# A change to a kernel

A Trainium2 kernel in Tile. Each change is traced through the code before it is run; then its result is given, and at the end why.

## The inputs

From the reference program:

~~~python
D_MODEL = 1024
BATCH = 1
SEQ = 512
DEPTH = 1
D_MIX = D_MODEL
HEAD_DIM = 64
SB_HEADS = 8
SB_WIDTH = SB_HEADS * HEAD_DIM
SG_HEADS = 8
SG_WIDTH = SG_HEADS * HEAD_DIM
D_IN = 3 * SB_WIDTH + 2 * SG_WIDTH
CHUNK = 128
Q_BLOCK = 128
N_GROUPS = 4
EXPERTS_PER_GROUP = 8
TOP_K = 2
D_EXPERT = 512
EPS = 1e-6
kernel_name = "hymba_style_stickbreak_sgmlp_hiermoe"
_drawn_inputs = setup_inputs
def setup_inputs(seed: int = 0) -> dict:
    key = jax.random.key(seed)
    ks = jax.random.split(key, 20)
    f32 = jnp.float32
    nrm = lambda k, shape, s: jax.random.normal(k, shape, f32) * s
    gain = lambda k, shape: 1.0 + 0.02 * jax.random.normal(k, shape, f32)
    L, G, E = DEPTH, N_GROUPS, EXPERTS_PER_GROUP
    return {
        "x": jax.random.normal(ks[0], (BATCH, SEQ, D_MODEL), f32),
        "attn_norm_g": gain(ks[1], (L, D_MODEL)),
        "w_in": nrm(ks[2], (L, D_MODEL, D_IN), D_MODEL ** -0.5),
        "sg_norm_g": gain(ks[3], (L, SG_WIDTH)),
        "w_spatial": nrm(ks[4], (L, SG_HEADS, CHUNK, CHUNK), CHUNK ** -0.5),
        "b_spatial": gain(ks[5], (L, SG_HEADS, CHUNK)),
        "sb_out_norm_g": gain(ks[6], (L, SB_WIDTH)),
        "sg_out_norm_g": gain(ks[7], (L, SG_WIDTH)),
        "w_out": nrm(ks[8], (L, D_MIX, D_MODEL), D_MIX ** -0.5),
        "ffn_norm_g": gain(ks[9], (L, D_MODEL)),
        "w_router_group": nrm(ks[10], (L, D_MODEL, G), D_MODEL ** -0.5),
        "b_router_group": nrm(ks[11], (L, G), 0.01),
        "w_router_expert": nrm(ks[12], (L, G, D_MODEL, E), D_MODEL ** -0.5),
        "b_router_expert": nrm(ks[13], (L, G, E), 0.01),
        "w_gate": nrm(ks[14], (L, G, E, D_MODEL, D_EXPERT), D_MODEL ** -0.5),
        "w_up": nrm(ks[15], (L, G, E, D_MODEL, D_EXPERT), D_MODEL ** -0.5),
        "w_down": nrm(ks[16], (L, G, E, D_EXPERT, D_MODEL), D_EXPERT ** -0.5),
        "final_norm_g": gain(ks[17], (D_MODEL,)),
    }
def setup_inputs(seed=0):
    import zlib
    import numpy as np
    out = dict(_drawn_inputs(seed))
    spreads = {}
    factors = {'sg_norm_g': 5.018,
     'b_spatial': 3.899,
     'sb_out_norm_g': 3.166,
     'sg_out_norm_g': 4.167,
     'ffn_norm_g': 3.012,
     'b_router_group': 4.4,
     'b_router_expert': 4.963,
     'final_norm_g': 2.876}
    for name, (base, spread) in spreads.items():
        noise = np.random.default_rng([zlib.crc32(name.encode()), seed]).standard_normal(out[name].shape)
        drawn = base * np.exp(spread * noise) if base else spread * noise
        out[name] = __import__('jax').numpy.asarray(drawn.astype(out[name].dtype))
    for name, factor in factors.items():
        out[name] = (out[name] * factor).astype(out[name].dtype)
    return out
~~~

## The kernel

This version passes the check below. Parts that the changes do not touch are left out, as marked.

~~~python
from contextlib import ExitStack
import concourse.bass as bass
import concourse.tile as tile
from concourse import mybir
from concourse.masks import make_identity
from concourse._compat import with_exitstack
F32 = mybir.dt.float32
F32R = mybir.dt.float32r
BF = mybir.dt.bfloat16
I32 = mybir.dt.int32
AF = mybir.ActivationFunctionType
OP = mybir.AluOpType
AX = mybir.AxisListType
ET = mybir.EngineType
PS = bass.MemoryType.PSUM
DR = bass.MemoryType.DRAM
P = 128
T = 512
NCH = 4
D = 1024
KD = 8
NH = 8
E = 32
F = 512
EPS = 1e-6
BIG = 1.0e30
SLOTS = 96
SL0 = 48
SL2 = 64
SL1 = SLOTS - SL0
R0 = SLOTS - SL2
PAD = 4096.0
NRB = 2
BUSY = (4, 2, 2, 6)
WARM = 10
LAG = 0
LEAD = 6
LEADT = 10
RPOOL = (1, 3)
PROG = ("qA aA qB f6 aB f2 tA hA lA tB sA f4 uA f2 x IA jA HB lB f1 mA eA f3 sB uB f3 x IB jB mB eB f5 x V f1",
        "qA aA qB aB f4 tA hA lA tB sA x f6 uA f4 IA jA HB lB mA eA f2 sB uB f2 IB jB mB eB f1 x V f2",
        "qA aA qB aB f4 tA hA lA tB sA x f6 uA f4 IA jA HB lB mA eA f2 sB uB f2 IB jB mB eB f1 x V f2",
        "w8 qA aA qB aB f4 tA hA lA tB sA x f6 uA f4 IA jA HB lB mA eA f2 sB uB f2 IB jB mB eB G f2 x V")
F1 = 7
NP = 2
E0 = 0
GUU = (0, 1)
NRC = 0
NSB = 8
NYB = 3
CB = 1
EV = (0, 1)
SPL = (0, 0, 1, 1, 2, 3, 4, 5, 5, 6, 7, 8, 9, 9, 9, 9, 9, 9)
POOLP = ((0, 2), (0, 2), (0,))
@with_exitstack
def layer_kernel(ctx, tc, xr, xT, gT, w_inT, w_inR, sgg, wsT, bsp, sbg, sog, w_out, ffp, ffg, wr, br,
                 w_gate, w_up, w_down, fing, out, dbg=None):
    nc = tc.nc
    dma = nc.sync.dma_start
    def bcast(ap2d, cols):
        return bass.AP(tensor=ap2d.tensor, offset=ap2d.offset, ap=[[0, P], [1, cols]])
    per = ctx.enter_context(tc.tile_pool(name="per", bufs=1))
    split = ctx.enter_context(tc.tile_pool(name="split", bufs=NSB))
    splits = [split] * NSB
    ringa = ctx.enter_context(tc.tile_pool(name="ringa", bufs=2))
    dram = ctx.enter_context(tc.tile_pool(name="dram", bufs=1, space=DR))
    h = per.tile([P, NCH, D], F32, name="h")
    xn_d = dram.tile([T, D], F32, name="xn_d")
    def raw_tile(name, pool=None):
        return (pool or ringa).tile([P, 4096], F32, tag="raw", name=name)
    def next_split():
        splits.append(splits.pop(0))
        return splits[-1]
    def more_splits(n, name, at):
        pool = ctx.enter_context(tc.tile_pool(name=name, bufs=n, side="right"))
        splits[at:at] = [pool] * n
    def split_piece(src, name, pool=False, at=None, later=None):
        if at is None:
            hi, lo = (next_split().tile(list(src.shape), F32R, tag="hi", name=f"{i}_{name}") for i in ("hi", "lo"))
        else:
            hi, lo = (at[0].tile(list(src.shape), F32R, tag=t_, bufs=at[1], name=f"{t_}_{name}")
                      for t_ in ("yh", "yl"))
        nc.scalar.copy(hi, src)
        def low(*i):
            (nc.gpsimd if pool else nc.vector).tensor_tensor(lo[:, *i], src[:, *i], hi[:, *i].bitcast(F32),
                                                             op=OP.subtract)
        if later is None:
            low()
        else:
            later.append(low)
        return hi, lo
    def mm3(ps, l, r, first, last):
        (lh, ll), (rh, rl) = l, r
        nc.tensor.matmul(ps, lh, rh, start=first, stop=False)
        nc.tensor.matmul(ps, lh, rl, start=False, stop=False)
        nc.tensor.matmul(ps, ll, rh, start=False, stop=last)
    fea_s, feb_s, xtp = ExitStack(), ExitStack(), ExitStack()
    fea = fea_s.enter_context(tc.tile_pool(name="fea", bufs=1))
    fec = fea_s.enter_context(tc.tile_pool(name="fec", bufs=1))
    feb = feb_s.enter_context(tc.tile_pool(name="feb", bufs=1))
    xt = xtp.enter_context(tc.tile_pool(name="xtp", bufs=1, side="right")).tile([P, KD, T], F32, name="xt")
    gTs = per.tile([P, KD], F32, name="gTs")
    wqk = [raw_tile("wqk0").rearrange("p (b k c) -> p b k c", b=4, k=KD), None, None]
    wrow = [None, None]
    def load_wT(t_, i):
        dma(wqk[t_][:, i], w_inT[:, t_ * 4 + i])
    begin = ExitStack()
    begin.enter_context(tc.manual_schedule())
    def load_wR(i):
        wrow[i] = raw_tile(f"wr{i}").rearrange("p (k c) -> p k c", k=KD)
        for k in range(0, KD, 2):
            dma(wrow[i][:, k:k + 2], w_inR[:, i, k:k + 2])
    dma(gTs, gT)
    for k in range(KD):
        if k % 2 == 0:
            for i in range(2):
                dma(wqk[0][:, i, k:k + 2], w_inT[:, i, k:k + 2])
        dma(xt[:, k], xT[:, k])
    load_wR(0)
    for c in range(NCH):
        dma(h[:, c], xr[c * P:(c + 1) * P])
    load_wT(0, 2)
    load_wT(0, 3)
    nc.scalar.preload_act_table_set("natural_log_exp_and_others")
    identf = per.tile([P, P], F32, name="identf")
    make_identity(nc, identf)
    jp = feb.tile([P, P], I32, name="jp")
    nc.gpsimd.iota(jp, pattern=[[1, P]], base=0, channel_multiplier=-1)
    mhalf = per.tile([P, NCH], F32, name="mhalf")
    nc.gpsimd.memset(mhalf, -0.5)
    slotf = per.tile([P, P], F32, name="slotf")
    nc.gpsimd.iota(slotf, pattern=[[1, P]], base=0, channel_multiplier=0, allow_small_or_imprecise_dtypes=True)
    second = per.tile([P, 1], F32, name="second")
    sec = feb.tile([P, P], F32, name="sec")
    nc.gpsimd.iota(sec, pattern=[[1, SL2], [0, 2]], base=R0, channel_multiplier=0,
                   allow_small_or_imprecise_dtypes=True)
    tlocf = per.tile([P, 1], F32, name="tlocf")
    nc.gpsimd.iota(tlocf, pattern=[[0, 1]], base=0, channel_multiplier=1, allow_small_or_imprecise_dtypes=True)
    codes = per.tile([P, NCH], F32, name="codes")
    nc.gpsimd.iota(codes, pattern=[[1, NCH]], base=-32, channel_multiplier=0, allow_small_or_imprecise_dtypes=True)
    tokc = per.tile([P, NCH], F32, name="tokc")
    nc.gpsimd.iota(tokc, pattern=[[P, NCH]], base=-int(PAD), channel_multiplier=1, allow_small_or_imprecise_dtypes=True)
    desc = per.tile([P, 32], F32, name="desc")
    nc.gpsimd.iota(desc, pattern=[[-1, 32]], base=32, channel_multiplier=0, allow_small_or_imprecise_dtypes=True)
    def rsqrt(dst, ms, n, add=EPS):
        nc.vector.tensor_scalar(ms, ms, add, None, op0=OP.add)
        nc.gpsimd.tensor_tensor(dst, ms, mhalf[:, :n], op=OP.pow)
    attp, zps = ExitStack(), ExitStack()
    mp = attp.enter_context(tc.tile_pool(name="mp", bufs=2, space=PS))
    zp = zps.enter_context(tc.tile_pool(name="zp", bufs=2, space=PS))
    def busy(pool, tag, n):
        ps = pool.tile([P, 512], F32, tag=tag, name="idle")
        for _ in range(n):
            nc.tensor.matmul(ps[:, :P], identf, identf, start=True, stop=True)
    xhi = fea.tile([P, KD, T], F32R, tag="mh", name="xhi")
    xlo = fea.tile([P, KD, T], F32R, tag="ml", name="xlo")
    def split_T(t_, i, pool=False):
        return split_piece(wqk[t_][:, i], f"w{t_}_{i}", pool)
    def split_pairs(i):
        hi, lo = (next_split().tile([P, KD, P], F32R, tag="hi", name=f"{n}_w0_{i}") for n in ("hi", "lo"))
        def pair(k):
            ks, src = slice(k, k + 2), wqk[0][:, i, k:k + 2]
            nc.scalar.copy(hi[:, ks], src)
            nc.vector.tensor_tensor(lo[:, ks], src, hi[:, ks].bitcast(F32), op=OP.subtract)
        return (hi, lo), pair
    (wq0, wq0_pair), (wk0, wk0_pair) = split_pairs(0), split_pairs(1)
    busy(mp, "mm", WARM)
    zq = zp.tile([P, 3, T], F32, tag="z", name="zq")
    for k in range(KD + LAG):
        if k < KD and k % 2 == 0:
            wq0_pair(k)
            wk0_pair(k)
        if k < KD:
            nc.scalar.activation(xhi[:, k], xt[:, k], AF.Copy, scale=gTs[:, k:k + 1])
            nc.vector.scalar_tensor_tensor(xlo[:, k], xt[:, k], gTs[:, k:k + 1], xhi[:, k].bitcast(F32),
                                           op0=OP.mult, op1=OP.subtract)
            mm3(zq[:, 0], (wq0[0][:, k], wq0[1][:, k]), (xhi[:, k], xlo[:, k]), k == 0, k == KD - 1)
        if k >= LAG:
            kk = k - LAG
            mm3(zq[:, 1], (wk0[0][:, kk], wk0[1][:, kk]), (xhi[:, kk], xlo[:, kk]), kk == 0, kk == KD - 1)
    nc.vector.scalar_tensor_tensor(sec, sec, 1.0, identf, op0=OP.mult, op1=OP.mult, accum_out=second)
    nc.vector.tensor_tensor(second, second, tlocf, op=OP.subtract)
    identb = feb.tile([P, P], BF, name="identb")
    nc.vector.tensor_copy(identb, identf)
    ucum = feb.tile([P, P], F32R, name="ucum")
    nc.vector.tensor_scalar(ucum, jp, 0.0, -1.0, op0=OP.is_le, op1=OP.mult)
    mones = feb.tile([P, P], F32R, name="mones")
    nc.vector.tensor_scalar(mones, jp, 0.0, -1.0, op0=OP.mult, op1=OP.add)
    cmask = feb.tile([P, P], BF, name="cmask")
    nc.vector.tensor_scalar(cmask, jp, 0.0, -BIG, op0=OP.is_le, op1=OP.mult)
    sggs = per.tile([P, NCH], F32, name="sggs")
    sbgs = per.tile([P, NCH], F32, name="sbgs")
    sogs = per.tile([P, NCH], F32, name="sogs")
    for t_, s_ in ((sggs, sgg), (sbgs, sbg), (sogs, sog)):
        dma(t_, s_)
    ms1 = per.tile([P, NCH], F32, name="ms1")
    rs1 = per.tile([P, NCH], F32, name="rs1")
    vgn = feb.tile([P, NCH, 512], F32, name="vgn")
    uT = feb.tile([P, NCH, T], F32, name="uT")
    sbT = feb.tile([P, NCH, T], F32, name="sbT")
    rsB = feb.tile([P, T], F32, name="rsB")
    xtp.close()
    att = ExitStack()
    ap_ = att.enter_context(tc.tile_pool(name="ap", bufs=1, side="right"))
    vr = ap_.tile([P, NCH, 512], F32, name="vr")
    steps, needs, at_step = [], [], [0]
    def add_T(t_, i, evac, lead, pool=False):
        cell, base = {}, len(steps)
        needs.append((base - lead, lambda: cell.update(w=split_T(t_, i, pool))))
        def step(k):
            if k == 0:
                cell["ps"] = mp.tile([P, T], F32, tag="mm", name=f"pT{t_}_{i}")
            w, wl = cell["w"]
            mm3(cell["ps"], (w[:, k], wl[:, k]), (xhi[:, k], xlo[:, k]), k == 0, k == KD - 1)
            if k == KD - 1:
                evac(cell["ps"])
        steps.extend((step, k) for k in range(KD))
    def add_R(i, evac, order, lead, pool):
        cell, base, seen = {}, len(steps), set()
        def split_R(j):
            cell[j] = split_piece(wrow[i][:, 2 * j:2 * j + 2], f"w{i}_{j}", j in pool)
        def step(c, k):
            if k == 0:
                cell["ps", c] = mp.tile([P, 512], F32, tag="mm", name=f"pR{i}_{c}")
            ps, ts_ = cell["ps", c], slice(c * P, (c + 1) * P)
            hi, lo = cell[k // 2]
            mm3(ps, (xhi[:, k, ts_], xlo[:, k, ts_]), (hi[:, k % 2], lo[:, k % 2]), k == 0, k == KD - 1)
            if k == KD - 1:
                evac(c, ps)
        for n, (c, k) in enumerate(order):
            if k // 2 not in seen:
                seen.add(k // 2)
                needs.append((base + n - lead, lambda j=k // 2: split_R(j)))
            steps.append((step, c, k))
    def ahead_of(n):
        while needs and needs[0][0] <= at_step[0] + n:
            needs.pop(0)[1]()
    def fill(n):
        for _ in range(n):
            ahead_of(0)
            f_, *a = steps[at_step[0]]
            at_step[0] += 1
            f_(*a)
    OFF = {0: 0, 1: 512, 3: 896, 2: 1024}
    ZW = 1280
    st, QK = {}, {}
    def evac_qk(hp, nm, ps, scale):
        t = ap_.tile([P, T], F32, tag="qk", bufs=2, name=f"{nm}{hp}")
        nc.vector.scalar_tensor_tensor(t, ps, scale, rsB, op0=OP.mult, op1=OP.mult)
        evacs.append(lambda: parts_qk(hp, nm, t))
    def parts_qk(hp, nm, t):
        st_ = ap_.tile([P, 2, T], F32R, tag=nm + "s", name=f"{nm}s{hp}")
        lo = ap_.tile([P, T], F32R, tag=nm + "l", name=f"{nm}l{hp}") if nm == "q" else None
        halves = slice(0, 64), slice(64, P)
        for r in range(2):
            own, other = halves[r], halves[1 - r]
            nc.scalar.copy(st_[own, r], t[own])
            if nm == "q":
                nc.scalar.copy(st_[other, r], t[own])
            nc.vector.tensor_tensor(st_[other, r] if lo is None else lo[own], t[own], st_[own, r].bitcast(F32),
                                    op=OP.subtract)
        QK[hp, nm] = (st_, lo)
    evacs = []
    def late_evacs():
        while evacs:
            evacs.pop(0)()
    def row_scales():
        for c in range(NCH):
            if c % 2 == 0:
                nc.scalar.activation(vgn[:, 2:4].rearrange("p a b -> p (a b)"), h[:, c], AF.Square,
                                     scale=1.0 / 32.0, accum_out=ms1[:, c:c + 1])
            else:
                nc.vector.scalar_tensor_tensor(vgn[:, 0:2].rearrange("p a b -> p (a b)"), h[:, c], 1.0 / 1024.0,
                                               h[:, c], op0=OP.mult, op1=OP.mult, accum_out=ms1[:, c:c + 1])
        rsqrt(rs1, ms1, NCH)
    def row_scales_T():
        for c in range(NCH):
            nc.tensor.transpose(zq[:, 2, c * P:(c + 1) * P], rs1[:, c:c + 1].to_broadcast([P, P]), identf)
        nc.scalar.copy(rsB, zq[:, 2])
    def att_qk(hd):
        hp, r0 = hd // 2, (hd % 2) * 64
        z = zp.tile([P, 1536], F32, tag="z", name=f"z{hd}")
        (qs, ql), (ks_, _) = QK[hp, "q"], QK[hp, "k"]
        rs_ = slice(r0, r0 + 64)
        for c in range(NCH):
            zc = z[:, OFF[c]:OFF[c] + T - c * P]
            ks = slice(c * P, (c + 1) * P)
            nc.tensor.matmul(zc, ks_[:, hd % 2, ks], qs[:, hd % 2, c * P:], start=c != 3, stop=False,
                             skip_group_check=True)
            nc.tensor.matmul(zc, ks_[rs_, hd % 2, ks], ql[rs_, c * P:], start=False, stop=False,
                             skip_group_check=True)
            nc.tensor.matmul(z[:, OFF[c]:OFF[c] + P], identb, cmask, start=False, stop=True, skip_group_check=True)
        st[hd] = {"z": z, "t": ap_.tile([P, ZW], F32, tag="t", bufs=2, name=f"t{hd}")}
    def att_act(hd):
        z, t = st[hd]["z"][:, :ZW], st[hd]["t"]
        nc.scalar.activation(t, z, AF.Abs)
        nc.scalar.activation(t, t, AF.Exp, scale=-1.0)
        nc.scalar.activation(t, t, AF.Ln, bias=1.0)
    def att_s(hd):
        z, t = st[hd]["z"][:, :ZW], st[hd]["t"]
        nc.vector.scalar_tensor_tensor(t, z, 0.0, t, op0=OP.max, op1=OP.add)
    def att_hi(hd, nm, copy):
        src = st[hd]["t"][:, 0 if nm == "s" else 512:]
        hi = st[hd][nm + "h"] = ap_.tile(list(src.shape), F32R, tag=nm + "h", name=f"{nm}h{hd}")
        copy(hi, src)
    def att_lo(hd, nm):
        src, hi = st[hd]["t"][:, 0 if nm == "s" else 512:], st[hd][nm + "h"]
        lo = st[hd][nm + "l"] = ap_.tile(list(src.shape), F32R, tag=nm + "l", name=f"{nm}l{hd}")
        nc.vector.tensor_tensor(lo, src, hi.bitcast(F32), op=OP.subtract)
    def att_sum(hd):
        t = st[hd]["t"]
        for a, b, n in ((OFF[2] + P, OFF[3], P), (OFF[1] + P, OFF[2], 2 * P)):
            nc.vector.tensor_tensor(t[:, a:a + n], t[:, a:a + n], t[:, b:b + n], op=OP.add)
    def att_cum(hd, lhs, nm, shift):
        z = st[hd]["z"]
        for x in (st[hd][nm + "h"], st[hd][nm + "l"]):
            for c in range(NCH - shift):
                w = T - (c + shift) * P
                src, dst = OFF[c + shift] - shift * 512, OFF[c] + shift * P
                nc.tensor.matmul(z[:, dst:dst + w], lhs, x[:, src:src + w], start=False, stop=False,
                                 skip_group_check=True)
    def att_exp(hd):
        nc.scalar.activation(st[hd]["t"], st[hd]["z"][:, :ZW], AF.Exp)
    def att_av(hp):
        for c in range(NCH):
            o, w = OFF[c], T - c * P
            for r in range(2):
                hd = 2 * hp + r
                nc.tensor.matmul(st[hd]["z"][r * 64:r * 64 + 64, c * P:512], vr[:, c, hd * 64:(hd + 1) * 64],
                                 st[hd]["t"][:, o:o + w], start=c == 0, stop=c == NCH - 1, skip_group_check=True)
        for r in range(2):
            nc.vector.tensor_copy(sbT[r * 64:r * 64 + 64, hp], st[2 * hp + r]["z"][r * 64:r * 64 + 64, :512])
    sqs, rsb = {}, {}
    def branch_sq(b, src, hp):
        if hp == 0:
            sqs[b] = feb.tile([P, T], F32, name=f"sq{b}")
            nc.scalar.activation(sqs[b], src[:, hp], AF.Square)
        else:
            t = feb.tile([P, T], F32, tag="sqt", bufs=2, name=f"sqt{b}_{hp}")
            nc.scalar.activation(t, src[:, hp], AF.Square)
            nc.gpsimd.tensor_tensor(sqs[b], sqs[b], t, op=OP.add)
    def branch_split(b, src, g, hp):
        nc.scalar.activation(mh[:, b * 4 + hp], src[:, hp], AF.Copy, scale=g[:, hp:hp + 1])
        nc.vector.scalar_tensor_tensor(ml[:, b * 4 + hp], src[:, hp], g[:, hp:hp + 1],
                                       mh[:, b * 4 + hp].bitcast(F32), op0=OP.mult, op1=OP.subtract)
    def branch_scale(b):
        pm = mp.tile([P, T], F32, tag="mm", name=f"pm{b}")
        for c in range(NCH):
            nc.tensor.matmul(pm[:, c:c + 1], sqs[b][:, c * P:(c + 1) * P], meanc, start=True, stop=True,
                             skip_group_check=True)
        msb = per.tile([P, NCH], F32, name=f"msb{b}")
        nc.vector.tensor_copy(msb, pm[:, :NCH])
        rsb[b] = per.tile([P, NCH], F32, name=f"rb{b}")
        rsqrt(rsb[b], msb, NCH)
    meanc = per.tile([P, 1], F32, name="meanc")
    nc.vector.memset(meanc, 1.0 / 512.0)
    wst = feb.tile([P, NH, P], F32, name="wst")
    bB = feb.tile([P, NCH, P], F32, name="bB")
    msv = per.tile([P, NCH], F32, name="msv")
    rsv = per.tile([P, NCH], F32, name="rsv")
    held = []
    def ev_vg(c, ps):
        if held is None:
            gelu_vg(c, ps)
        else:
            held.append(lambda: gelu_vg(c, ps))
    def gelu_vg(c, ps):
        nc.scalar.activation(vgn[:, c], ps, AF.Gelu_apprx_tanh, scale=rs1[:, c:c + 1])
        sq_ = feb.tile([P, T], F32, tag="sqt", bufs=2, name=f"sqv{c}")
        nc.scalar.activation(sq_, vgn[:, c], AF.Square, scale=512.0 ** -0.5, accum_out=msv[:, c:c + 1])
        rsqrt(rsv[:, c:c + 1], msv[:, c:c + 1], 1)
        nc.vector.tensor_scalar(vgn[:, c], vgn[:, c], rsv[:, c:c + 1], None, op0=OP.mult)
    def ev_u(hp, ps):
        nc.vector.tensor_tensor(uT[:, hp], ps, rsB, op=OP.mult)
        f_ = lambda: nc.scalar.activation(uT[:, hp], uT[:, hp], AF.Gelu_apprx_tanh)
        if held is None:
            f_()
        else:
            held.append(f_)
    def load_qk(t_):
        wqk[t_] = raw_tile(f"wqk{t_}").rearrange("p (b k c) -> p b k c", b=4, k=KD)
        for i in range(4):
            load_wT(t_, i)
    wo, PW = [None, None], {}
    def load_wo(b):
        wo[b] = raw_tile(f"wo{b}").rearrange("p (k c) -> p k c", k=NCH)
        for n in range(2):
            dma(wo[b][:, :, n * 512:(n + 1) * 512], w_out[b][:, :, n * 512:(n + 1) * 512])
    def split_wo(b, n, i):
        src = wo[b][:, 2 * i:2 * i + 2, n * 512:(n + 1) * 512]
        PW.setdefault((b, n), []).append(split_piece(src, f"o{b}_{n}_{i}"))
    def also(f_, *a):
        needs.append((needs[-1][0], lambda: f_(*a)))
    add_R(0, lambda c, ps: nc.scalar.activation(vr[:, c], ps, AF.Copy, scale=rs1[:, c:c + 1]),
          [(c, k) for j in range(4) for c in (0, 1) for k in (2 * j, 2 * j + 1)]
          + [(c, k) for c in (2, 3) for k in range(KD)], LEAD, RPOOL)
    also(load_wR, 1)
    for hp in range(1, NCH):
        for j, (nm, scale) in enumerate((("q", 0.125), ("k", 1.0))):
            add_T(hp // 2, 2 * (hp % 2) + j, lambda ps, hp=hp, nm=nm, scale=scale: evac_qk(hp, nm, ps, scale),
                  LEAD if (hp, j) == (1, 0) else LEADT, True)
        if hp % 2:
            also(load_qk, hp // 2 + 1)
    for hp in (0, 1):
        add_T(2, hp, lambda ps, hp=hp: ev_u(hp, ps), LEADT, True)
    add_R(1, ev_vg, [(c, k) for c in range(NCH) for k in range(KD)], LEAD, RPOOL)
    also(load_wo, 0)
    for hp in (2, 3):
        add_T(2, hp, lambda ps, hp=hp: ev_u(hp, ps), LEAD if hp == 2 else LEADT, True)
    also(load_wo, 1)
    fill(12)
    row_scales()
    fill(2)
    row_scales_T()
    evac_qk(0, "q", zq[:, 0], 0.125)
    evac_qk(0, "k", zq[:, 1], 1.0)
    fill(2)
    late_evacs()
    fill(F1)
    def both(hp):
        att_av(hp)
        branch_sq(0, sbT, hp)
    ops = {"q": att_qk, "a": att_act, "t": att_s, "s": att_sum, "e": att_exp,
           "h": lambda hd: att_hi(hd, "s", nc.vector.tensor_copy), "H": lambda hd: att_hi(hd, "s", nc.scalar.copy),
           "i": lambda hd: att_hi(hd, "n", nc.vector.tensor_copy), "I": lambda hd: att_hi(hd, "n", nc.scalar.copy),
           "l": lambda hd: att_lo(hd, "s"), "j": lambda hd: att_lo(hd, "n"),
           "u": lambda hd: att_cum(hd, ucum, "s", 0), "m": lambda hd: att_cum(hd, mones, "n", 1)}
    for hp in range(NCH):
        for x in PROG[hp].split():
            if x[0] == "f":
                fill(int(x[1:]))
            elif x == "x":
                late_evacs()
            elif x == "V":
                both(hp)
            elif x[0] == "w":
                ahead_of(int(x[1:]))
            elif x == "G":
                nc.scalar.preload_act_table_set("gelu_apprx_tanh_and_others")
                held, now = None, held
                for f_ in now:
                    f_()
            else:
                ops[x[0]](2 * hp + (x[1] == "B"))
    att.close()
    ringb = ctx.enter_context(tc.tile_pool(name="ringb", bufs=NRB, side="right"))
    more_splits(4, "split2", len(splits))
    keep = ctx.enter_context(tc.tile_pool(name="keep", bufs=1, side="right"))
    tril = feb.tile([P, P], F32, name="tril")
    nc.gpsimd.tensor_scalar(tril, jp, 0.0, None, op0=OP.is_ge)
    dma(wst, wsT)
    nc.gpsimd.tensor_tensor(wst, wst, tril[:, None, :].to_broadcast([P, NH, P]), op=OP.mult)
    for r in range(2):
        dma(bB[r * 64:(r + 1) * 64], bass.AP(tensor=bsp.tensor, offset=bsp.offset + r * P,
                                             ap=[[0, 64], [2 * P, NCH], [1, P]]))
    W = {}
    nraw = [0]
    def load_w(e, i):
        t_ = raw_tile(f"r{e}_{i}", rings[nraw[0] % len(rings)])
        nraw[0] += 1
        n = 4 if (e, i) == (E - 1, 2) else NP if e >= E0 else 1
        for j in range(n):
            js = slice(j * 4096 // n, (j + 1) * 4096 // n)
            dma(t_[:, js], (w_gate, w_up, w_down)[i][e][:, js])
        W.setdefault(e, [None] * 3)[i] = t_
    order = [(0, 0), (0, 1)] + [x for e in range(1, E - 1) for x in ((e, 0), (e - 1, 2), (e, 1))]
    order += [(E - 1, 0), (E - 1, 1), (E - 2, 2), (E - 1, 2)]
    nload = [0]
    def load_next(n=1):
        for x in order[nload[0]:nload[0] + n]:
            load_w(*x)
        nload[0] += n
    rings = [ringb] * NRB + [ringa] * 2
    load_next(NRB)
    wrs = fec.tile([P, KD, 36], F32, name="wrs")
    dma(wrs, wr)
    ffgs = fec.tile([P, KD], F32, name="ffgs")
    dma(ffgs, ffg)
    brB = fec.tile([P, 36], F32, name="brB")
    dma(brB, bcast(br, 36))
    fill(len(steps) - at_step[0] - 10)
    for n, i in ((0, 0), (0, 1), (1, 0)):
        split_wo(0, n, i)
    fill(10)
    nc.scalar.preload_act_table_set("natural_log_exp_and_others")
    mh = fea.tile([P, KD, T], F32R, tag="mh", name="mhi")
    ml = fea.tile([P, KD, T], F32R, tag="ml", name="mlo")
    zps.close()
    wp = ExitStack()
    op_ = wp.enter_context(tc.tile_pool(name="op", bufs=3, space=PS))
    tp = wp.enter_context(tc.tile_pool(name="tp", bufs=1, space=PS))
    rp = wp.enter_context(tc.tile_pool(name="rp", bufs=1, space=PS))
    def wo_mm(ps, b, n, c, *ks):
        ts_ = slice(c * P, (c + 1) * P)
        for k in ks:
            hi, lo = PW[b, n][k // 2]
            mm3(ps, (mh[:, b * 4 + k, ts_], ml[:, b * 4 + k, ts_]), (hi[:, k % 2], lo[:, k % 2]), k == 0, k == 3)
    def wo_add(ps, b, n, c):
        cs = slice(n * 512, (n + 1) * 512)
        nc.vector.scalar_tensor_tensor(h[:, c, cs], ps, rsb[b][:, c:c + 1], h[:, c, cs], op0=OP.mult, op1=OP.add)
    def mix(hp):
        mx = mp.tile([P, T], F32, tag="mm", name=f"mx{hp}")
        for c in range(NCH):
            for r in range(2):
                hd = 2 * hp + r
                nc.tensor.matmul(mx[r * 64:(r + 1) * 64, c * P:(c + 1) * P], vgn[:, c, hd * 64:(hd + 1) * 64],
                                 wst[:, hd], start=True, stop=True, skip_group_check=True)
        tmp = feb.tile([P, T], F32, tag="sqt", bufs=2, name=f"tm{hp}")
        nc.vector.scalar_tensor_tensor(tmp.rearrange("p (c t) -> p c t", c=NCH), mx.rearrange("p (c t) -> p c t", c=NCH),
                                       sggs[:, hp:hp + 1], bB[:, hp, None, :].to_broadcast([P, NCH, P]),
                                       op0=OP.mult, op1=OP.add)
        nc.vector.tensor_tensor(uT[:, hp], uT[:, hp], tmp, op=OP.mult)
    XS, PC, GU, HS, YS, SG, SEL = {}, {}, {}, {}, {}, {}, {}
    def split_w(e, i, *pcs, pool=None, at=None, later=None):
        for pc in pcs:
            src = W[e][i][:, pc * 1024:(pc + 1) * 1024].rearrange("p (a c) -> p a c", a=2)
            PC[e, i, pc] = split_piece(src, f"e{e}_{i}_{pc}", pc in (POOLP[i] if pool is None else pool), at, later)
    early_splits = [(split_wo, 0, 1, 1), (split_wo, 1, 0, 0), (split_wo, 1, 0, 1), (split_wo, 1, 1, 0),
                    (split_wo, 1, 1, 1)]
    early_splits += [(split_w, 0, 0, pc) for pc in range(4)]
    def ahead(u):
        for f_ in early_splits[SPL[u]:SPL[u + 1]]:
            f_[0](*f_[1:])
            if f_ in ((split_wo, 0, 1, 1), (split_w, 0, 0, 0), (split_w, 0, 0, 3)):
                load_next()
# ... lines 526 to 534 left out
    for u in range(8):
        n, c = divmod(u, 4)
        ps = op_.tile([P, 512], F32, tag="o", name=f"o0_{n}_{c}")
# ... lines 538 to 550 left out
    early = ctx.enter_context(tc.tile_pool(name="early", bufs=1, side="right"))
    xg = [early.tile([SLOTS, D], F32, name="xg0")]
    nc.gpsimd.memset(xg[0], 0.0)
    rws = ExitStack()
    rw = rws.enter_context(tc.tile_pool(name="rw", bufs=1))
    ffB = rw.tile([P, KD, P], F32, name="ffB")
    dma(ffB, bcast(ffp, D))
    trib = rw.tile([P, P], BF, name="trib")
    nc.gpsimd.tensor_scalar(trib, slotf, tlocf, None, op0=OP.is_gt)
    onesb = rw.tile([P, P], BF, name="onesb")
    nc.gpsimd.memset(onesb, 1.0)
    def labels(t_, *runs):
        o = 0
        for v, w, m in runs:
            nc.gpsimd.iota(t_[:, o:o + w * m], pattern=[[1, w], [0, m]], base=v, channel_multiplier=0,
                           allow_small_or_imprecise_dtypes=True)
            o += w * m
    lab1 = rw.tile([P, SL1], F32, name="lab1")
    labels(lab1, (SL2, R0, 1), (SL0, SL2 - SL0, 1))
    perm = early.tile([P, 2, P], F32, name="perm")
# ... lines 571 to 574 left out
    lg = rp.tile([P, NCH, 36], F32, name="lg")
    pos_ps = rp.tile([P, 160], F32, name="pos_ps")
    sps = mp.tile([P, 64], F32, tag="mm", name="sps")
    msh = rw.tile([P, 2, NCH], F32, name="msh")
    rs2 = per.tile([P, NCH], F32, name="rs2")
    L = rw.tile([P, NCH, 36], F32, name="L")
    G4 = L[:, :, :4]
    gm = rw.tile([P, NCH], F32, name="gm")
    m1 = rw.tile([P, NCH], F32, name="m1")
    m2 = rw.tile([P, NCH], F32, name="m2")
    oab = keep.tile([P, 2, NCH, 32], BF, name="oab")
    code = rw.tile([P, 2, NCH, 2, 32], BF, name="code")
    soh = rw.tile([P, 2, NCH, SL0], BF, name="soh")
    pos = keep.tile([P, 2, NCH], F32, name="pos")
    hT, xn = {}, {}
    def rt(name, *shape, dt=F32):
        return rw.tile([P, *shape], dt, name=name)
    def tred(o, i, op):
        nc.vector.tensor_reduce(o, i, axis=AX.X, op=op)
    def square(c, n):
        sq_ = rw.tile([P, 512], BF, tag="sq", bufs=1, name=f"rsq{c}_{n}")
        nc.scalar.activation(sq_, h[:, c, n * 512:(n + 1) * 512], AF.Square,
                             scale=1.0 / 32.0, accum_out=msh[:, n, c:c + 1])
        if n == 0:
            nc.vector.tensor_scalar(msh[:, 0, c:c + 1], msh[:, 0, c:c + 1], EPS, None, op0=OP.add)
        else:
            rsqrt(rs2[:, c:c + 1], msh[:, 1, c:c + 1], 1, msh[:, 0, c:c + 1])
    def with_gain(c, n, eng):
        if n == 0:
            xn[c] = rw.tile([P, KD, P], F32, tag="xn", bufs=2, name=f"xn{c}")
        ps_ = slice(n * 64, (n + 1) * 64)
        eng.tensor_tensor(xn[c][:, :, ps_], h[:, c, n * 512:(n + 1) * 512].rearrange("t (p k) -> t k p", k=KD),
                          ffB[:, :, ps_], op=OP.mult)
    def store_xn(c):
        nc.scalar.activation(xn[c], xn[c], AF.Copy, scale=rs2[:, c:c + 1])
        dma(xn_d[c * P:(c + 1) * P], xn[c])
    def turn(c, n):
        pt = tp.tile([P, 512], F32, tag="pt", name=f"pt{c}_{n}")
        for k in range(4):
            kk = n * 4 + k
            nc.tensor.transpose(pt[:, k * P:(k + 1) * P], h[:, c, kk * P:(kk + 1) * P], identf)
        hT[c, n] = rw.tile([P, 4, P], F32, tag="hT", bufs=2, name=f"hT{c}_{n}")
        nc.scalar.copy(hT[c, n], pt.rearrange("p (k t) -> p k t", k=4))
    def logits(c, n):
        for k in range(4):
            nc.tensor.matmul(lg[:, c], hT[c, n][:, k], wrs[:, n * 4 + k], start=n == 0 and k == 0,
                             stop=n == 1 and k == 3, skip_group_check=True)
    def first_max(name, val, mx, n):
        sc = rw.tile([P, n], F32, tag=f"sc{n}", bufs=2, name=name + "_s")
        m = rw.tile([P, 1], F32, tag="fm", bufs=4, name=name + "_m")
        nc.vector.scalar_tensor_tensor(sc, val, mx, desc[:, :n], op0=OP.is_equal, op1=OP.mult)
        yield
        tred(m, sc, OP.max)
        yield
        return sc, m
    def route(c):
# ... lines 631 to 636 left out
        pen = rw.tile([P, 4], F32, tag="pen", bufs=2, name=f"pen{c}")
        nc.vector.tensor_scalar(pen, sc, m, -BIG, op0=OP.not_equal, op1=OP.mult)
        yield
        em = rw.tile([P, 32], F32, tag="em", bufs=2, name=f"em{c}")
# ... lines 641 to 659 left out
    def go(n, *gens):
        for _ in range(n):
            for g in gens:
                next(g, None)
    def pos_mm(c):
        ms = [(trib if cc == c else onesb, oab[:, w, cc]) for cc in range(c + 1) for w in range(2)]
        for i, (l_, r_) in enumerate(ms):
            nc.tensor.matmul(pos_ps[:, c * 32:(c + 1) * 32], l_, r_, start=i == 0, stop=i == len(ms) - 1,
                             skip_group_check=True)
    def positions(c):
        for w in range(2):
            jk = rw.tile([P, 32], F32, tag="jk", bufs=2, name=f"jk{c}_{w}")
            nc.vector.scalar_tensor_tensor(jk, pos_ps[:, c * 32:(c + 1) * 32], 1.0, oab[:, w, c], op0=OP.mult,
                                           op1=OP.mult, accum_out=pos[:, w, c:c + 1])
        nc.vector.tensor_tensor(soh[:, :, c], slotf[:, None, :SL0].to_broadcast([P, 2, SL0]),
                                pos[:, :, c:c + 1].to_broadcast([P, 2, SL0]), op=OP.is_equal)
    def onehot(oh, lab, n, sh):
        nc.vector.tensor_tensor(oh[:, :, :n], lab[:, None, :n].to_broadcast([P, 8, n]),
                                sh.rearrange("p w c -> p (w c)")[:, :, None].to_broadcast([P, 8, n]), op=OP.is_equal)
    def shifted(base, pool, name):
        sh = pool.tile([P, 2, NCH], F32, tag="ssh", bufs=1, name=f"ssh{name}")
        nc.vector.tensor_scalar(sh, pos, float(-base), None, op0=OP.add)
        return sh
    def rows_mm(ps, oh, cs, n):
        for c in cs:
            for w in range(2):
                nc.tensor.matmul(ps[:n], oh[:, w, c], code[:, w, c].rearrange("p a e -> p (a e)"),
                                 start=w == 0 and c == 0, stop=w == 1 and c == NCH - 1, skip_group_check=True)
    def rows(ps, name, n):
        tl = rw.tile([P, 32], F32, tag="stl", bufs=1, name=f"stl{name}")
        nc.vector.tensor_scalar(tl[:n], ps[:n, :32], PAD, None, op0=OP.add)
        gi = keep.tile([P, 32], I32, name=f"gi{name}")
        nc.vector.scalar_tensor_tensor(gi[:n], ps[:n, 32:], 128.0, tl[:n], op0=OP.mult, op1=OP.add)
        return gi
    R = [route(c) for c in range(NCH)]
    for u in range(9):
        c, n = divmod(u, 2)
        pc, pn = divmod(u - 1, 2)
        if u < 8:
            ps = op_.tile([P, 512], F32, tag="o", name=f"o1_{n}_{c}")
# ... lines 700 to 737 left out
    ge = keep.tile([P, NCH, 4], F32, name="ge")
    rr = keep.tile([P, NCH], F32, name="rr")
# ... lines 740 to 748 left out
    for c in range(NCH):
        for w in range(2):
            nc.tensor.matmul(pos_ps[:, 128:160], onesb, oab[:, w, c], start=c == 0 and w == 0,
                             stop=c == NCH - 1 and w == 1, skip_group_check=True)
    GI = [rows(sps, "a", SL0)]
    def gather(e, part):
        n, o = ((SL0, SL1), (SL1, 0))[part]
        gi = GI[part]
        nc.gpsimd.indirect_dma_start(out=xg[e % 2][o:o + n], out_offset=None, in_=xn_d,
                                     in_offset=bass.IndirectOffsetOnAxis(ap=gi[:n, e:e + 1], axis=0),
                                     bounds_check=T - 1, oob_is_err=False)
    counts = {}
    def count(e, en):
        if (e, en) not in counts:
            counts[e, en] = nc.values_load(cnt[:1, e:e + 1], engines=[en], min_val=0, max_val=T)
        return counts[e, en]
    def over(e):
        with tc.If(count(e, ET.Pool) > SL0):
            gather(e, 1)
    gather(0, 0)
    cnt = keep.tile([P, 33], I32, name="cnt")
    nc.vector.tensor_copy(cnt[:, :32], pos_ps[:, 128:160])
    gb = tp.tile([P, 64], F32, tag="pt", name="spsb")
# ... lines 772 to 775 left out
    busy(op_, "o", BUSY[3])
    GI.append(rows(gb, "b", SL1))
    over(0)
    cmx = rt("cmx", 1)
    tred(cmx, pos_ps[:, 128:160], OP.max)
    two = keep.tile([P, 32], F32, name="two")
    nc.vector.tensor_scalar(two, pos_ps[:, 128:160], float(SL2), None, op0=OP.is_le)
    nc.vector.tensor_copy(cnt[:, 32:33], cmx)
    rsel = keep.tile([P, 32], F32, name="rsel")
# ... lines 785 to 789 left out
    late = ctx.enter_context(tc.tile_pool(name="late", bufs=1))
    xg.append(late.tile([SLOTS, D], F32, name="xg1"))
# ... lines 792 to 795 left out
    mo = ctx.enter_context(tc.tile_pool(name="mo", bufs=1))
    def tokens(name):
        t_ = mo.tile([P, T], mybir.dt.int16, tag="tokf", name="tokf" + name)
        nc.gpsimd.iota(t_, pattern=[[1, T]], base=0, channel_multiplier=0)
        return t_
    def weights(name):
        gs, den = (mo.tile([P, NCH], F32, tag=t_, name=t_ + name) for t_ in ("gs", "den"))
        cw = mo.tile([P, 2, NCH], F32, tag="cw", name="cw" + name)
        cf = mo.tile([P, 8, 2, 32], F32, tag="oh", bufs=2, name="cf" + name)
# ... lines 805 to 813 left out
    def slot_tables(ps, oh, cf):
        for i in range(8):
            nc.tensor.matmul(ps, oh[i], cf[:, i].rearrange("p a e -> p (a e)"), start=i == 0, stop=i == 7)
    psg = ctx.enter_context(tc.tile_pool(name="psg", bufs=2, space=PS))
    psm = ctx.enter_context(tc.tile_pool(name="psm", bufs=6, space=PS))
    def bank(name, *shape):
        return psm.tile([P, *shape], F32, tag="m", name=name)
    S2 = 2 * SLOTS
    def blocks(t_, k):
        return t_[:, :k * S2].rearrange("p (k s a) -> p k s a", k=k, a=2)
    def parts(xs, x):
        nc.scalar.copy(xs[:, :, :, 0], x)
        nc.vector.tensor_tensor(xs[:, :, :, 1], x, xs[:, :, :, 0].bitcast(F32), op=OP.subtract)
    xs2 = [mo.tile([P, KD * S2 + 2 * R0], F32R, name=f"xs_{i}") for i in range(2)]
    hs1 = mo.tile([P, 4 * S2 + 2 * R0], F32R, name="hs")
    for t_ in (*xs2, hs1):
        nc.scalar.activation(t_[:, -2 * R0:], identf[:, :2 * R0], AF.Copy, scale=0.0)
    def prep(e):
        xs = xs2[e % 2]
        for n in range(2):
            px = bank(f"px{e}_{n}", 4, SLOTS)
            for k in range(4):
                kk = 4 * n + k
                nc.tensor.transpose(px[:, k], xg[e % 2][:, kk * P:(kk + 1) * P], identf[:SLOTS, :SLOTS])
            ks = slice(4 * n, 4 * n + 4)
            parts(blocks(xs, KD)[:, ks], px)
        XS[e] = xs
        SEL[e] = mo.tile([P, SLOTS], F32, tag="sel", bufs=2, name=f"sel{e}")
        nc.vector.tensor_scalar(SEL[e], slotf[:, :SLOTS], rsel[:, e:e + 1], None, op0=OP.is_equal)
    def product(e, terms, first, last):
        mm = nc.tensor.matmul
# ... lines 845 to 855 left out
    def gate_up(e, i):
        ps = GU[e, i] = psg.tile([P, F], F32, tag="gu", name=f"gu{e}_{i}")
        product(e, [(XS[e], k, PC[e, i, k // 2][0][:, k % 2], PC[e, i, k // 2][1][:, k % 2], ps)
                    for k in range(KD)], [k == 0 for k in range(KD)], [k == KD - 1 for k in range(KD)])
    def evac(e, i, eng=None, pool=None):
        SG[e, i] = (pool or mo).tile([P, 4, P], F32, tag="hi" if pool else "sg", name=f"sg{e}_{i}")
        (nc.scalar.copy, nc.vector.tensor_copy)[EV[i] if eng is None else eng](
            SG[e, i], GU[e, i].rearrange("s (p j) -> s j p", j=4))
    def turned(e, i):
        ft = bank(f"ft{e}_{i}", 4, SLOTS)
        for j in range(4):
            nc.tensor.matmul(ft[:, j], SG[e, i][:, j], SEL[e], start=True, stop=True, skip_group_check=True)
        return ft
    def act_gate(e):
        g = mo.tile([P, 4, SLOTS], F32, tag="g", name=f"g{e}")
        nc.scalar.activation(g, turned(e, 0), AF.Silu)
        SG[e] = g
    def gated(e):
        nc.vector.tensor_tensor(SG[e], turned(e, 1), SG[e], op=OP.mult)
    def act_up(e, hs=None):
        gated(e)
        HS[e] = hs1 if hs is None else hs
        parts(blocks(HS[e], 4), SG[e])
    def down(e):
        YS[e] = [bank(f"y{e}_{n}", 512) for n in range(2)]
        b = [(j, n) for j in range(4) for n in range(2)]
        product(e, [(HS[e], j, PC[e, 2, j][0][:, n], PC[e, 2, j][1][:, n], YS[e][n]) for j, n in b],
                [j == 0 for j, _ in b], [j == 3 for j, _ in b])
    def results(e, ph=None, pl=None, tag=None):
        if tag is None:
            yh = mo.tile([P, D], F32R, tag="yh", bufs=NYB, name=f"yh{e}")
            yl = mo.tile([P, D], F32R, tag="yl", bufs=NYB, name=f"yl{e}")
        else:
            yh, yl = ph.tile([P, D], F32R, tag=tag, name=f"yh{e}"), pl.tile([P, D], F32R, tag=tag, name=f"yl{e}")
        for n in range(2):
            cs = slice(n * 512, (n + 1) * 512)
            nc.scalar.activation(yh[:, cs], YS[e][n], AF.Copy, scale=tab[:, 1, e:e + 1])
            nc.vector.scalar_tensor_tensor(yl[:, cs], YS[e][n], tab[:, 1, e:e + 1], yh[:, cs].bitcast(F32),
                                           op0=OP.mult, op1=OP.subtract)
        YS[e] = (yh, yl)
    OHT = {}
    def target(e, at=None):
        OHT[e] = mo.tile([P, T], F32R, tag="oh", bufs=2, name=f"oh{e}") if at is None else at
        (nc.vector if at is None else nc.gpsimd).tensor_scalar(OHT[e], tokf, tab[:, 0, e:e + 1], None, op0=OP.is_equal)
    def add_rows(ps, e, u, first, last):
        (yh, yl), oh = YS[e], OHT[e]
        c, n = divmod(u, 2)
        for i, y in enumerate((yh, yl)):
            nc.tensor.matmul(ps, oh[:, c * P:(c + 1) * P], y[:, n * 512:(n + 1) * 512], start=first and i == 0,
                             stop=last and i == 1)
    def into_h(ps, u):
        c, n = divmod(u, 2)
        cs = slice(n * 512, (n + 1) * 512)
        nc.vector.tensor_tensor(h[:, c, cs], ps, h[:, c, cs], op=OP.add)
    def combine(es, *units):
        for u in units:
            ps = bank(f"cb{es[0]}_{u}", 512)
            for e in es:
                add_rows(ps, e, u, e == es[0], e == es[-1])
            into_h(ps, u)
    tab = keep.tile([P, 2, 32], F32, name="tab")
    def tables():
        tabd = mo.tile([P, 2, 32], F32, name="tabd")
        cf = weights("t")
        ohf = mo.tile([P, 8, SLOTS], F32, tag="yh", bufs=NYB, name="ohf")
# ... lines 921 to 936 left out
    EN = [ET.PE, ET.Activation, ET.DVE, ET.Pool, ET.SP]
    def big(e, nm, gi, tf, tok):
        def tl(name, *shape):
            return mo.tile([P, *shape], F32, tag="yh", bufs=NYB, name=name + nm)
        def weights_of(i):
            for j in range(4):
                w = mo.tile([P, 1024], F32, tag="yl", bufs=NYB, name=f"w2{nm}_{i}_{j}")
                dma(w, (w_gate, w_up, w_down)[i][e][:, j * 1024:(j + 1) * 1024])
                yield j, w
# ... lines 946 to 951 left out
        for n in range(2):
            px = bank(f"p2{nm}_{n}", 4, P)
            for k in range(4):
                kk = 4 * n + k
# ... lines 956 to 958 left out
        for i in range(2):
            ps = bank(f"g2{nm}_{i}", F)
            for j, w in weights_of(i):
                for a in range(2):
                    nc.tensor.matmul(ps, x2[:, 2 * j + a], w[:, a * 512:(a + 1) * 512], start=j == 0 and a == 0,
                                     stop=j == 3 and a == 1)
            pg.append(ps)
        g2 = tl("gg", 4, P)
        nc.scalar.activation(g2, pg[0].rearrange("s (p j) -> s j p", j=4), AF.Silu)
        nc.vector.tensor_tensor(g2, pg[1].rearrange("s (p j) -> s j p", j=4), g2, op=OP.mult)
        ft = bank(f"f2{nm}", 4, P)
        for j in range(4):
            nc.tensor.transpose(ft[:, j], g2[:, j], identf)
        h2 = tl("h2", 4, P)
        nc.vector.tensor_copy(h2, ft)
        y2 = tl("y2", D)
        py = [bank(f"yy{nm}_{n}", 512) for n in range(2)]
        for j, w in weights_of(2):
            for n in range(2):
# ... lines 978 to 982 left out
        for c in range(NCH):
            for n in range(2):
                cs = slice(n * 512, (n + 1) * 512)
                ps = bank(f"c2{nm}_{c}_{n}", 512)
                nc.tensor.matmul(ps, oh[:, c * P:(c + 1) * P], y2[:, cs], start=True, stop=True)
                nc.vector.tensor_tensor(h[:, c, cs], ps, h[:, c, cs], op=OP.add)
    def beyond():
        n_max = nc.values_load(cnt[:1, 32:33], engines=EN, min_val=0, max_val=T)
        with tc.If(n_max > SLOTS):
            tok, cf = tokens("b"), weights("b")
            for j in range(4):
                with tc.If(n_max > SLOTS + j * P):
                    oh2 = mo.tile([P, 8, P], F32, tag="yh", bufs=NYB, name=f"oh2{j}")
# ... lines 996 to 998 left out
                    tf = mo.tile([P, 2, 32], F32, tag="tf", name=f"tf{j}")
                    gi = mo.tile([P, 32], I32, tag="gi2", name=f"gi2{j}")
# ... lines 1001 to 1090 left out
    def adds(u, *es_):
        new = u not in last
        if new:
            last[u] = psg.tile([P, F], F32, tag="gu", name=f"cl{u}") if u in GUU else bank(f"cl{u}", 512)
        for e in es_:
            add_rows(last[u], e, u, new and e == es_[0], e == b)
    split_w(b, 0, 2, 3, pool=(2,))
    load_next()
# ... lines 1099 to 1120 left out
    finB = next_split().tile([P, D], F32, tag="hi", name="finB")
# ... lines 1122 to 1131 left out
    ms3 = per.tile([P, NCH, 2], F32, name="ms3")
    rs3 = per.tile([P, NCH], F32, name="rs3")
    sq3 = next_split().tile([P, 512], F32, tag="hi", name="sq3")
    o = [next_split().tile([P, D], F32, tag="hi", name=f"o{c}") for c in range(NCH)]
    def squares(c, n):
        cs = slice(n * 512, (n + 1) * 512)
        nc.scalar.activation(sq3, h[:, c, cs], AF.Square, scale=1.0 / 32.0, accum_out=ms3[:, c, n:n + 1])
    def mean(c):
        nc.vector.tensor_scalar(ms3[:, c, :1], ms3[:, c, :1], ms3[:, c, 1:], EPS, op0=OP.add, op1=OP.add)
        nc.gpsimd.tensor_tensor(rs3[:, c:c + 1], ms3[:, c, :1], mhalf[:, :1], op=OP.pow)
    def gained(c, *ns):
        cs = slice(ns[0] * 512, ns[-1] * 512 + 512)
        nc.gpsimd.tensor_tensor(o[c][:, cs], h[:, c, cs], finB[:, cs], op=OP.mult)
        return c, cs
    def scaled(c, cs, act=False):
        if act:
            nc.scalar.activation(o[c][:, cs], o[c][:, cs], AF.Copy, scale=rs3[:, c:c + 1])
        else:
            nc.vector.scalar_tensor_tensor(o[c][:, cs], h[:, c, cs], rs3[:, c:c + 1], finB[:, cs], op0=OP.mult,
                                           op1=OP.mult)
        dma(out[c * P:(c + 1) * P, cs], o[c][:, cs])
    halves = slice(0, 512), slice(512, D)
    def unit(u):
        c, n = divmod(u, 2)
        adds(u, *((a, b) if c > 0 else (b,)))
        into_h(last[u], u)
        squares(c, n)
# ... lines 1159 to 1187 left out
    def cols(v, n):
        return c(v.reshape(n, P).T)
# ... lines 1190 to 1213 left out
_OUT = (1, 512, 1024)
def kernel(**inputs):
# ... lines 1216 to 1220 left out
    aps = {k: nc.dram_tensor(k, a.shape, mybir.dt.from_np(a.dtype), kind="ExternalInput").ap()
           for k, a in arrays.items()}
    res = nc.dram_tensor("res", (T, D), F32, kind="ExternalOutput").ap()
# ... lines 1224 to 1228 left out
~~~

## The check

Each version is built for the chip and then run in the instruction-level simulator with its race detector on. The run must end, and the outputs must be finite and agree with the reference within bounds. A version can fail by a data race, a semaphore race, a deadlock, NaN or inf, wrong values, a read of memory that it has not written, or a refusal by the build. The simulator fills memory that was never written with NaN and refuses most reads of bytes that still belong to an earlier tile. Tile gives a tile its slot at its first write; tiles of one tag take their slots in the order in which the code first writes them, while other ready work may be reordered; a deadlock over slots is found when the kernel is built.

## Change 1, to the kernel above

~~~diff
--- before.py
+++ after.py
@@ -37,10 +37,10 @@
 LEAD = 6
 LEADT = 10
 RPOOL = (1, 3)
-PROG = ("qA aA qB f6 aB f2 tA hA lA tB sA f4 uA f2 x IA jA HB lB f1 mA eA f3 sB uB f3 x IB jB mB eB f5 x V f1",
-        "qA aA qB aB f4 tA hA lA tB sA x f6 uA f4 IA jA HB lB mA eA f2 sB uB f2 IB jB mB eB f1 x V f2",
-        "qA aA qB aB f4 tA hA lA tB sA x f6 uA f4 IA jA HB lB mA eA f2 sB uB f2 IB jB mB eB f1 x V f2",
-        "w8 qA aA qB aB f4 tA hA lA tB sA x f6 uA f4 IA jA HB lB mA eA f2 sB uB f2 IB jB mB eB G f2 x V")
+PROG = ("qA aA qB f6 aB f2 tA hA lA tB sA f4 uA f3 IA jA HB lB f1 mA eA x f3 sB uB f3 IB jB x f1 mB eB f5 x V f2",
+        "qA aA qB aB f4 tA hA lA tB sA x f6 uA f4 IA jA HB lB mA eA f2 sB uB f2 IB jB f1 mB x eB f1 V f2",
+        "qA aA qB aB f4 tA hA lA tB sA x f6 uA f4 IA jA HB lB mA eA f2 sB uB f2 IB jB f1 mB x eB f1 V f2",
+        "w8 qA aA qB aB f4 tA hA lA tB sA x f6 uA f4 IA jA HB lB mA eA f2 sB uB f2 IB jB f1 mB eB G f1 x V")
 F1 = 7
 NP = 2
 E0 = 0
@@ -232,11 +232,12 @@
                 seen.add(k // 2)
                 needs.append((base + n - lead, lambda j=k // 2: split_R(j)))
             steps.append((step, c, k))
+    limit = [0]
     def ahead_of(n):
         while needs and needs[0][0] <= at_step[0] + n:
             needs.pop(0)[1]()
     def fill(n):
-        for _ in range(n):
+        for _ in range(min(n, limit[0] - at_step[0])):
             ahead_of(0)
             f_, *a = steps[at_step[0]]
             at_step[0] += 1
@@ -247,7 +248,7 @@
     def evac_qk(hp, nm, ps, scale):
         t = ap_.tile([P, T], F32, tag="qk", bufs=2, name=f"{nm}{hp}")
         nc.vector.scalar_tensor_tensor(t, ps, scale, rsB, op0=OP.mult, op1=OP.mult)
-        evacs.append(lambda: parts_qk(hp, nm, t))
+        evacs.append((hp, lambda: parts_qk(hp, nm, t)))
     def parts_qk(hp, nm, t):
         st_ = ap_.tile([P, 2, T], F32R, tag=nm + "s", name=f"{nm}s{hp}")
         lo = ap_.tile([P, T], F32R, tag=nm + "l", name=f"{nm}l{hp}") if nm == "q" else None
@@ -261,9 +262,9 @@
                                     op=OP.subtract)
         QK[hp, nm] = (st_, lo)
     evacs = []
-    def late_evacs():
-        while evacs:
-            evacs.pop(0)()
+    def late_evacs(hp):
+        while evacs and evacs[0][0] <= hp:
+            evacs.pop(0)[1]()
     def row_scales():
         for c in range(NCH):
             if c % 2 == 0:
@@ -408,6 +409,7 @@
     for hp in (2, 3):
         add_T(2, hp, lambda ps, hp=hp: ev_u(hp, ps), LEAD if hp == 2 else LEADT, True)
     also(load_wo, 1)
+    limit[0] = len(steps)
     fill(12)
     row_scales()
     fill(2)
@@ -415,7 +417,7 @@
     evac_qk(0, "q", zq[:, 0], 0.125)
     evac_qk(0, "k", zq[:, 1], 1.0)
     fill(2)
-    late_evacs()
+    late_evacs(0)
     fill(F1)
     def both(hp):
         att_av(hp)
@@ -426,18 +428,19 @@
            "l": lambda hd: att_lo(hd, "s"), "j": lambda hd: att_lo(hd, "n"),
            "u": lambda hd: att_cum(hd, ucum, "s", 0), "m": lambda hd: att_cum(hd, mones, "n", 1)}
     for hp in range(NCH):
+        limit[0] = 64 + 16 * hp
         for x in PROG[hp].split():
             if x[0] == "f":
                 fill(int(x[1:]))
             elif x == "x":
-                late_evacs()
+                late_evacs(hp + 1)
             elif x == "V":
                 both(hp)
             elif x[0] == "w":
                 ahead_of(int(x[1:]))
             elif x == "G":
                 nc.scalar.preload_act_table_set("gelu_apprx_tanh_and_others")
-                held, now = None, held
+                held, now, limit[0] = None, held, len(steps)
                 for f_ in now:
                     f_()
             else:
~~~

### Trace

1. The diff, hunk by hunk.
- `PROG`: positions of `f`, `x` and `V` move; the per-head operations `q a t h l s u I j H m e` keep their order.
- `limit = [0]` and `min(n, limit[0] - at_step[0])` in `fill`: a cap on the step counter; no buffer is touched.
- `evac_qk` / `late_evacs(hp)`: queue entries become pairs `(hp, f)`. This governs when `parts_qk` writes tags `qs`, `ql`, `ks` (bufs 1) and releases `qk` (bufs 2).
- - `limit[0] = len(steps)` before the first fill, `late_evacs(0)`, `limit[0] = 64 + 16 * hp`, `late_evacs(hp + 1)`, and in `G` a third target `limit[0]`: of these, the `limit[0]` edits bear on the PSUM tag `mm` (bufs 2) and the tiles kept live by `held`.

2. Step numbering. `add_R(0, ...)` gives 16 + 16 = 32 steps, 0..31. The q/k tiles of hp 1, 2, 3 take 32..47, 48..63 and 64..79. `ev_u` 0 and 1 take 80..95, `add_R(1, ...)` takes 96..127, and `ev_u` 2 and 3 take 128..143. The total is 144. So 64 + 16·hp gives 64, 80, 96, 112: the end of q/k for hp 2, the end of q/k for hp 3, the end of u1, and the end of the second R chunk.

3. Is `fill` called while the cap is still 0? `limit[0] = len(steps)` stands just before `fill(12)`, so the cap there is 144. Fills 12 + 2 + 2 + 7 bring `at_step` to 23. `row_scales_T` and the two `evac_qk(0, ...)` lie in between, and `late_evacs(0)` takes both entries with hp 0. Q0 and k0 are thus present for `qA`.

4. hp 0, cap 64, start 23. f6→29, f2→31, f4→35, f3→38, f1→39, then `x` with no entry. f3→42 runs step 39, which evacuates q1; f3→45; `x` runs parts of q1. f1→46, f5→51 runs step 47, which evacuates k1; `x` runs parts of k1; `V`; f2→53. The cap never bites. Does `V` have `vr` whole? Step 31 has run by 35, so all four chunks of `vr` are written. Both `QK[1, "q"]` and `QK[1, "k"]` exist before `qA` of hp 1.

5. hp 1, cap 80, start 53. f4→57 runs step 55, which evacuates q2; the first `x` runs its parts. f6→63, f4→67 runs step 63 (k2), f2→69, f2→71, f1→72 runs step 71 (q3). The second `x` sees the queue k2, q3 and calls `late_evacs(2)`. Could q3's parts ask for q2's slots before `qA` of hp 2 reads them? The condition `evacs[0][0] <= hp` stops at (3, q3), so only k2's parts run. Then f1→73, `V`, f2→75. Head pair 2 has both parts.

6. hp 2, cap 96, start 75. `qA` and `qB` read hp 2 first; f4→79. `x` calls `late_evacs(3)`, which runs q3's parts. f6→85 runs step 79 (k3), f4→89, f2→91, f2→93, f1→94; `x` runs k3's parts. f1→95, `V`, and f2 becomes min(2, 96 − 95) = 1, giving 96. hp 3 finds q3 and k3.

7. Do the single-buffer tags `qs`, `ql`, `ks` wait on something issued later? Every `x` stands after both `qA` and `qB` of its pair, and those are the last readers of the older tiles. The releases precede the new writes in code order, so no later PE instruction is needed.

8. The tag `qk` has two slots for q0, k0, q1, k1, q2, k2, q3, k3. q3's first write is at step 71 and needs q2's slot; q2's parts ran when the counter was 57. k3's first write at step 79 needs k2's slot; k2's parts ran at 72. k2 at step 63 needs k1's, released at 51. q2 at step 55 needs q1's, released at 45. No overlap is left.

9. hp 3, cap 112, start 96. `w8` pops needs up to 104. The R1 pieces have needs 90, 92, 94, 96. j0 to j2 were popped during steps 90..95, and `w8` pops j3 and `load_wo(0)`. Does j3 find a slot in `split`? Eight tiles hold u0, u1, j0 and j1. j2 takes u0's, which was last read at step 87. j3 takes u1's, last read at step 95, already issued. `load_wo(0)` takes the raw slot of `wr1`, whose last split is j3, popped just before it.

10. Then f4→100, f6→106, f4→110, f2→112, f2 and f1 give 0. Step 103 queues `gelu_vg(0, ps)` and step 111 queues `gelu_vg(1, ps)` in `held`, so both `mm` slots stay live. Would a third tile wait for a Gelu issued only at `G`? Step 112 is the first to call `mp.tile` for `pR1_2`, and `min(n, limit[0] - at_step[0])` gives zero there. Nothing else between 112 and `G` uses `mp`: `sB uB IB jB mB eB` use `z` and SBUF tiles. The PE therefore does not stall before `mB`, so `eB` can proceed.

11. `G`: `held, now, limit[0] = None, held, len(steps)` evaluates the right side first, so `now` is the old list and the cap becomes 144. The list holds u0, u1, vg0, vg1. Their inputs `uT`, the two PSUM tiles and `rs1` are written. `eB` precedes the table load, so no Exp follows the switch there; the Trainium skill page "ScalarE: Activation LUTs" says a function missing from the active set yields wrong data without a fault. The following `V` uses Square, as `gelu_vg` itself does; table placement is not otherwise altered.

12. f1→113: step 112 takes the slot of vg0, whose reader has been issued. `x` finds an empty queue. `V` reads `t` for both heads, which `eA` and `eB` wrote. Tag `sqt` (bufs 2): sqv0 and sqv1 use the slots of earlier Squares whose GpSimd adds were issued at `V` of hp 1 and 2; `branch_sq` of hp 3 then takes sqv0's slot, read by nothing later.

13. The tail: `fill(len(steps) - at_step[0] - 10)` is fill(21), reaching 134; the cap is 144. After the `split_wo` calls, `fill(10)` reaches 144. Every step is run and every need (122, 126) is popped. Before `more_splits` the next unpopped need is still 122, so the rotation of `splits` is unshifted.

14. Between `jB` and `mB` the added f1 puts PE matmuls of the `mm` banks among writes to `z`. Different tiles have separate banks, and accumulation into `z` uses `start=False`; the PSUM page limits the clearing of bits by the first matmul to its own bank, so `z` keeps its partial sums.

15. Weighing: no new tile, shape or operand appears, and the queue order meets each read. The riskiest new access is the pair of `mm` tiles held to `G`, closed by the cap 64 + 48 = 112 against step 112; next is q3's early evacuation, closed by `evacs[0][0] <= hp`. The forecast is that the version passes.

Verdict before the run: it passes the check (chance of passing: 92 in 100).

### Result

The version passed the check.

## Why change 1 passed

A near version deadlocked:

~~~text
DeadlockException: Deadlock detected!
Tile pR1_2_1151 (needed by I-1152, InstMatmult from kernel.py::94) is waiting for a slot of tag 'mm' of pool 'mp' (bufs=2); all of that tag's slots are held by pR1_0_1036, pR1_1_1103.
If the tiles on a line above must be live at the same time, raise bufs= for their tag or give some of them another tag.
  line 1224, in kernel: with tile.TileContext(nc) as tc:
~~~

From that version to this one:

~~~diff
--- before.py
+++ after.py
@@ -233,9 +233,10 @@
                 needs.append((base + n - lead, lambda j=k // 2: split_R(j)))
             steps.append((step, c, k))
+    limit = [0]
     def ahead_of(n):
         while needs and needs[0][0] <= at_step[0] + n:
             needs.pop(0)[1]()
     def fill(n):
-        for _ in range(n):
+        for _ in range(min(n, limit[0] - at_step[0])):
             ahead_of(0)
             f_, *a = steps[at_step[0]]
@@ -409,4 +410,5 @@
         add_T(2, hp, lambda ps, hp=hp: ev_u(hp, ps), LEAD if hp == 2 else LEADT, True)
     also(load_wo, 1)
+    limit[0] = len(steps)
     fill(12)
     row_scales()
@@ -427,4 +429,5 @@
            "u": lambda hd: att_cum(hd, ucum, "s", 0), "m": lambda hd: att_cum(hd, mones, "n", 1)}
     for hp in range(NCH):
+        limit[0] = 64 + 16 * hp
         for x in PROG[hp].split():
             if x[0] == "f":
@@ -438,5 +441,5 @@
             elif x == "G":
                 nc.scalar.preload_act_table_set("gelu_apprx_tanh_and_others")
-                held, now = None, held
+                held, now, limit[0] = None, held, len(steps)
                 for f_ in now:
                     f_()
~~~

The easiest place to break is the PSUM tag `mm` with two slots. Before `G`, `ev_vg` puts each Gelu in `held`, so `pR1_0` (steps 96 to 103) and `pR1_1` (104 to 111) keep their slots until `G` issues the readers. A third tile that the TensorE queue asks for ahead of `mB` can never start.

Without the cap, the same `PROG` counts 53, 75, 97 at the starts of hp 1, 2 and 3. In hp 3, `f4`, `f6`, `f4` reach 111, and the `f2` after `eA` runs step 112, whose first matmul needs `pR1_2`. `uB` and `mB` stand behind it on the TensorE queue, `eB` needs `mB`, and the held Gelus are issued after `eB`. The message names exactly this: `pR1_2_1151` waiting, both slots held by `pR1_0_1036` and `pR1_1_1103`.

In this version `min(n, limit[0] - at_step[0])` with `limit[0] = 64 + 16 * hp` trims the last fill of hp 2 to 96 and stops hp 3 at 112, before step 112 runs. `G` then raises the cap to `len(steps)` and issues the readers.

The deciding rule is the two-slot limit, from the code and the message. The near version's deadlock is found at build, so no program reaches a chip.

The trace in hindsight. The forecast was right, for the real cause. Step 10 decided it: two `mm` tiles held, the cap at 112, and step 112 the first to ask for `pR1_2`. Steps 2 to 6 supply the counts 144, 23, 53, 75, 96 and 112, and all recount correctly; so do the slot orders in steps 8 and 9 and the 113, 134, 144 of steps 12 and 13. The pass settles, for the simulator, the early evacuation of q3 in step 5 and the split slots in step 9. No step rested on left-out lines.

To carry over. When fill counts in a hand-scheduled program move, recount the step counter up to the point where deferred readers are issued, and check that the PSUM tiles of their tag still held for those readers, together with the next one first written before that point, are no more than the tag has slots.
